# A change to a kernel

A Trainium2 kernel in raw Bass. Each change is traced through the code before it is run; then its result is given, and at the end why.

## The inputs

From the reference program:

~~~python
D_MODEL = 1024
BATCH = 1
SEQ = 256
DEPTH = 1
MEM_LEN = 256
D_MIX = D_MODEL
SSD_DIM = D_MIX // 2
SSD_HEAD_DIM = 64
SSD_HEADS = SSD_DIM // SSD_HEAD_DIM
SSD_GROUPS = 2
SSD_STATE = 64
CONV_K = 4
CHUNK = 128
SB_DIM = D_MIX - SSD_DIM
SB_HEAD_DIM = 64
SB_HEADS = SB_DIM // SB_HEAD_DIM
Q_BLOCK = 128
XA_HEADS = 4
XA_HEAD_DIM = 128
XA_DIM = XA_HEADS * XA_HEAD_DIM
D_FF = 4 * D_MODEL
EPS = 1e-5
GN = SSD_GROUPS * SSD_STATE
CONV_DIM = SSD_DIM + 2 * GN
IN_DIM = SSD_DIM + CONV_DIM + SSD_HEADS + 3 * SB_DIM
DEPTH_2 = 2
N_MIXERS = 2
N_CONV_LAYERS = (DEPTH_2 + N_MIXERS - 1) // N_MIXERS
N_NSA_LAYERS = DEPTH_2 // N_MIXERS
CONV_WIDTH = 31
N_HEADS = 16
HEAD_DIM = 64
N_KV = 4
GROUP = N_HEADS // N_KV
ROT_DIM = HEAD_DIM // 4
ROPE_THETA = 500000.0
CMP_LEN = 32
CMP_STRIDE = 16
CMP_HIDDEN = 256
SEL_LEN = 64
SEL_TOPK = 16
WINDOW = 512
D_FF_2 = 2816
FFN_CONV_WIDTH = 3
EPS_2 = 1e-6
PROJ_SIZES = (N_HEADS * HEAD_DIM,) + (N_KV * HEAD_DIM,) * 6 + (3 * N_HEADS,)
def setup_inputs(seed=0):
    out = dict(first_inputs(seed))
    for name, value in second_inputs(seed + 1).items():
        if name != "x":
            out[name + "_2"] = value
    return out
def setup_inputs(seed=0):
    import zlib
    import numpy as np
    out = dict(_drawn_inputs(seed))
    spreads = {}
    factors = {'conv_b': 3.416,
     'ssd_norm_g': 4.237,
     'sb_norm_g': 4.076,
     'norm_xa_g': 8.0,
     'norm_mem_g': 8.0,
     'norm_ff_g': 3.09,
     'conv_b_pw1_2': 3.88,
     'conv_ln_b_2': 4.075,
     'nsa_q_norm_2': 8.0,
     'nsa_kc_norm_2': 8.0,
     'nsa_ks_norm_2': 8.0,
     'nsa_kw_norm_2': 8.0,
     'nsa_pe_k_2': 8.0,
     'ffn_b_dw_2': 4.377}
    for name, (base, spread) in spreads.items():
        noise = np.random.default_rng([zlib.crc32(name.encode()), seed]).standard_normal(out[name].shape)
        drawn = base * np.exp(spread * noise) if base else spread * noise
        out[name] = __import__('jax').numpy.asarray(drawn.astype(out[name].dtype))
    for name, factor in factors.items():
        out[name] = (out[name] * factor).astype(out[name].dtype)
    return out
~~~

## The kernel

This version passes the check below. Parts that the changes do not touch are left out, as marked.

~~~python
from contextlib import ExitStack
import numpy as np
import concourse.bass as bass
from concourse import mybir
P = 128
T = 256
TT = T // P
D = 1024
KD = D // P
CH = 1024
RAW = 6
SPL = 4
AHEAD = 3
# ... lines 14 to 17 left out
UP_TILES = 2816 // P
CONV_W = 31
PE_TAPS = 12
N_CMP = (T - 32) // 16 + 1
# ... lines 22 to 32 left out
START = {}
_n = 0
for _name, _count in LAYERS:
    START[_name] = _n
# ... lines 37 to 65 left out
NORMS = ["mix", "mem", "ssd", "sb", "xa", "ff", "final", "mix2_0", "ln", "ffn2_0", "mix2_1", "ffn2_1"]
NORM = {n: i for i, n in enumerate(NORMS)}
# ... lines 68 to 81 left out
def program(nc, x_d, mem_d, stream_d, vec_d, const_d, small_d, out_d):
    stack = ExitStack()
    with stack:
        def sb(name, shape, dt=F32, where=stack):
            return where.enter_context(nc.sbuf_tensor(name, shape, dt))
        sems = {}
        def sem(name):
            if name not in sems:
                sems[name] = stack.enter_context(nc.semaphore(name))
            return sems[name]
        X = sb("X", [P, KD, T])
        G = sb("G", [P, KD, T])
        GY = sb("GY", [P, KD, T])
        SQ = sb("SQ", [P, KD, T])
# ... lines 96 to 98 left out
        WH, WL = sb("WH", [P, SPL, CH], F32R), sb("WL", [P, SPL, CH], F32R)
        VEC = sb("VEC", [P, N_VEC])
        CON = sb("CON", [P, N_CONST])
        SML = sb("SML", [P, N_SMALL])
# ... lines 103 to 109 stand in the diff
            inner.close()
            return got
        A = group([("XP", [P, 6, T + 4], F32), ("CV", [P, 6, T], F32), ("XB", [P, 6, T], F32),
# ... lines 113 to 120 left out
        XP, CV, XB, ZT, QT, KT, V, MEM = (A[n] for n in ("XP", "CV", "XB", "ZT", "QT", "KT", "V", "MEM"))
        MK, MV, DTR, DT, DTE, AN, EAL = (A[n] for n in ("MK", "MV", "DTR", "DT", "DTE", "AN", "EAL"))
# ... lines 123 to 137 left out
        C = group([("GU", [P, 2, T], F32), ("UH", [P, 2, T], F32R), ("UL", [P, 2, T], F32R),
                   ("TA", [P, 2, T], F32), ("AP_", [P, 2, T + 2], F32), ("CA", [P, 2, T], F32),
# ... lines 140 to 151 stand in the diff
        acc = stack.enter_context(nc.psum_tensor("acc", [P, 2, 512], F32))
        big = stack.enter_context(nc.psum_tensor("big", [P, 4, 512], F32))
        mis = stack.enter_context(nc.psum_tensor("mis", [P, 2, 512], F32))
        raw_loaded = [sem(f"raw_loaded{i}") for i in range(RAW)]
        w_high, w_low_dve, w_low_pool, w_used = sem("w_high"), sem("w_low_dve"), sem("w_low_pool"), sem("w_used")
        acc_free = sem("acc_free")
        gx_ready, xh_ready, xl_ready = sem("gx_ready"), sem("xh_ready"), sem("xl_ready")
        gy_ready, yh_ready, yl_ready = sem("gy_ready"), sem("yh_ready"), sem("yl_ready")
        sq_ready, nps_ready, rstd_ready = sem("sq_ready"), sem("nps_ready"), sem("rstd_ready")
        dve_chain, act_chain, pool_chain = sem("dve_chain"), sem("act_chain"), sem("pool_chain")
        def vec(name, i=0):
            return VEC[:, VCOL[name] + i:VCOL[name] + i + 1]
        def con(name, a=0, b=None):
            w = dict(CONSTS)[name]
            return CON[:, CCOL[name] + a:CCOL[name] + (w if b is None else b)]
        def small(name):
            return SML[:, SCOL[name]:SCOL[name] + dict(SMALLS)[name]]
        last_chunk = min(N_CHUNKS, {1: START["w_out"] + 8, 2: START["ff"], 3: START["pw1"], 4: START["ffn0"],
                                    5: START["nsa_kc"], 6: START["ffn1"]}.get(UPTO, N_CHUNKS))
        TILE = {}
        n = 0
# ... lines 173 to 179 stand in the diff
            return START["ff"] + (0 if j == 0 else 2 * j - 1)
        def ff_down(j):
# ... lines 182 to 184 left out
        class Chain:
            def __init__(self, eng, sem_):
                self.eng, self.sem, self.base, self.k, self.turn, self.per = eng, sem_, 0, 0, None, 0
            def add(self, ins):
                self.k += 1
                ins.then_inc(self.sem, 1)
                return self.value()
# ... lines 192 to 194 left out
            def link(self, ins):
                self.eng.wait_ge(self.sem, self.add(ins))
# ... lines 197 to 208 left out
            def to(self, n):
                while self.issued < min(n, last_chunk):
                    self.one(0, 0, self.issued)
                    self.issued += 1
# ... lines 213 to 218 left out
        XSTAT = DSX[:, :].rearrange("p (s a t) -> p s a t", s=3, a=2)
# ... lines 220 to 236 left out
            return XB[:, 2 * (h % 2):2 * (h % 2) + 2, :]
        def XO(h):
# ... lines 239 to 246 stand in the diff
        SC, PC = (GY[:, i:i + 2, :].rearrange("p k (a n) -> p (k a) n", n=16) for i in (0, 2))
        HREP = GY[:, 4:6, :].rearrange("p s (h m) -> p s h m", h=2)
        OT = GY[:, 6:8, :].rearrange("p s (t f) -> p s t f", t=2)
        OB = KCV[:, 0:2, :].rearrange("p s (b t f) -> p s b t f", b=2, t=2)
        QR, RH, SH, LH, T1, T2 = (HS[:, i] for i in range(6))
        PP = CBUF.rearrange("p a g t -> p (a g t)")[:, 0:1536].rearrange("p (s b n) -> p s b n", s=2, b=2)
        PT = HS.rearrange("p a b t -> p (a b t)")[:, 0:1536].rearrange("p (s b n) -> p s b n", s=2, b=2)
        NORMED = 12
        N_HEADS2 = 16
        def normed_chunk(n):
# ... lines 257 to 263 stand in the diff
                    pe.wait_ge(sem("hrs_done"), n)
                w = T if n < NORMED else 60
                pe.matmul(mis[:, 0, 0:w], con("block_ones"), SH[:, n % 2, 0:w], start=True, stop=True,
                          skip_group_check=True).then_inc(sem("hn_ps"), 1)
            def rotate(n):
                pe.wait_ge(sem("hqn_done"), n + 1)
                if n >= 1:
                    pe.wait_ge(sem("hrot_read"), n)
                x = KN[:, n % 2] if n < 4 else QN[:, n - 4]
                pe.matmul(mis[:, 1, 0:T], con("rope"), x, start=True, stop=True,
                          skip_group_check=True).then_inc(sem("rope_ps"), 1)
# ... lines 275 to 282 stand in the diff
                                    small("w_gate")[:, k * 48:k * 48 + 48], start=k == 0, stop=k == KD - 1,
                                    skip_group_check=True)
            ins.then_inc(sem("gate_ps"), 1)
# ... lines 286 to 308 stand in the diff
                                        small("cv_w2")[:, P * ht:P * ht + P], start=ht == 0, stop=ht == 1,
# ... lines 310 to 326 stand in the diff
                    tile(normed_chunk(n), normed_tile(n), XH, XL)
                if 1 <= n <= NORMED:
# ... lines 329 to 337 left out
            pe.wait_ge(sem("pc_done"), 1)
            for s_ in range(2):
                for tt in range(TT):
                    ins = pe.transpose(big[:, 2, s_ * T + tt * P:s_ * T + tt * P + P],
                                       PC.rearrange("p (t j) n -> p t (j n)", t=2)[:, tt, s_ * P:s_ * P + P], con("ident"))
# ... lines 343 to 358 stand in the diff
                ins.then_inc(sem("at_s"), 1)
# ... lines 360 to 368 left out
            def outputs(hh):
# ... lines 370 to 374 left out
                for br in range(2):
# ... lines 376 to 384 stand in the diff
                o, q = acc[:, 1, 0:T], slice(32 * (j % 4), 32 * (j % 4) + 32)
                if j >= 1:
                    pe.wait_ge(yl_ready, Y_BASE["nsa"] + j)
                pe.matmul(o, VB[q, j // 4, :], PCT[q, j // 4, :], start=True, stop=False, skip_group_check=True)
                pe.wait_ge(sem("at_ot"), 2 * j + 2)
                for tt in range(TT):
                    ins = pe.matmul(o[:, tt * P:tt * P + P], OT[:, j % 2, tt, :], con("ident"), start=False, stop=tt == 1,
                                    skip_group_check=True)
                ins.then_inc(sem("at_pair"), 1)
            pe.wait_ge(acc_free, TILE["nsa_out"])
# ... lines 395 to 403 left out
        def act_nsa(act, ch, sp, rstd):
            link = ch.link
            def square(n, ready):
                act.wait_ge(acc_free, ready)
                act.activation(SH[:, n % 2], QR[:, n % 2], ACT.Square).then_inc(sem("hsq_done"), 1)
            def head_rstd(n):
# ... lines 410 to 414 left out
                act.activation(RH[:, n % 2, 0:w], LH[:, n % 2, 0:w], ACT.Exp, scale=-0.5).then_inc(sem("hrs_done"), 1)
# ... lines 416 to 424 stand in the diff
                act.wait_ge(acc_free, TILE["nsa_kc"] + 2 * kv + 2)
                for gp in range(2):
                    src = KCV[64 * gp:64 * gp + 64, 2 * kv:2 * kv + 2, :]
                    dst = CBUF[:, kv].rearrange("p (b a) t -> p b a t", a=2)[:, :, gp, :]
                    act.dma_start(dst[0:64], src).then_inc(sem(f"cbuf_loaded{kv}"), 16)
                    act.dma_start(dst[64:128, :, 0:T - 1], src[:, :, 1:T]).then_inc(sem(f"cbuf_loaded{kv}"), 16)
            def z_high(kv):
                act.wait_ge(sem("zf_done"), kv + 1)
                act.activation(ZH[:, kv], ZF[:, kv], ACT.Copy).then_inc(sem("zh_done"), 1)
            for n in range(NORMED + 1):
# ... lines 435 to 441 left out
                if n == 3:
                    z_high(1)
                    sp.to(START["nsa_q"] + AHEAD)
                if n == 5:
# ... lines 446 to 456 stand in the diff
            act.activation(SC[:, :, 0:N_CMP], SC[:, :, 0:N_CMP], ACT.Exp).then_inc(sem("sc_exp"), 1)
            sp.to(START["nsa_out"] + AHEAD)
            act.wait_ge(sem("pct_ps"), 1)
            act.activation(PCT.rearrange("p s t -> p (s t)"), big[:, 2, :], ACT.Copy).then_inc(sem("pct_done"), 1)
            for i in range(N_HEADS2 + 3):
                if 1 <= i <= N_HEADS2:
# ... lines 463 to 465 left out
                    act.activation(PT[:, (i - 1) % 2, 0, :], mis[:, 0, 0:384], ACT.Copy).then_inc(sem("at_pt_act"), 1)
                if i < N_HEADS2:
# ... lines 468 to 470 left out
                    for br in range(2):
                        for tt, (a, b) in enumerate(((0, P), (P, P + T))):
                            ins = act.activation(PP[:, i % 2, br, a:b], big[:, 2 * (i % 2) + br, a:b], ACT.Exp,
                                                 bias=RM3[:, i % 2, br, tt:tt + 1],
# ... lines 475 to 482 left out
        def dve_nsa(dve, ch, sp, used, scaled, rstd_done):
            link = ch.link
            link(dve.tensor_scalar(GQ8[:, 0:1], vec("q_g"), 0.125, None, ALU.mult))
            link(dve.tensor_copy(IDR[:, :], con("ident")))
            dve.tensor_copy(NCR[:, :], con("neg_causal")).then_inc(sem("consts_rounded"), 1)
            rstd_done("mix2_1")
            for i in range(4):
                sp.to(START["nsa_kc"] + i + 1 + AHEAD)
                used(START["nsa_kc"] + i)
                scaled(KCV[:, i], TILE["nsa_kc"] + i, wait=False)
            def normed(n):
                dve.wait_ge(sem("hrs_done"), n + 1)
                x = KN[:, n % 2] if n < 4 else QN[:, n - 4]
                g = vec("ks_g") if n < 2 else vec("kw_g") if n < 4 else GQ8[:, 0:1]
# ... lines 497 to 508 stand in the diff
                for a in range(2):
                    x = CBUF[:, kv, :, 16 * a:16 * a + 240].rearrange("p g (n b two) -> p b g n two", b=8, two=2)[:, :, :, :, 0]
                    v = VEC[:, VCOL[pe_] + 8 * a:VCOL[pe_] + 8 * a + 8].unsqueeze(2).unsqueeze(2).broadcast_to([P, 8, 4, N_CMP])
                    last = ch.add(dve.tensor_tensor(ZF[:, kv, 8 * a:8 * a + 8, :].rearrange("p b (g n) -> p b g n", g=4),
                                                    x, v, ALU.add))
                dve.wait_ge(dve_chain, last)
                dve.sem_inc(sem("zf_done"), 1)
            def z_low(kv):
# ... lines 517 to 550 stand in the diff
            for n in range(NORMED + 2):
                if n < NORMED:
                    sp.to(normed_chunk(n) + 1 + AHEAD)
                    used(normed_chunk(n))
                    if n >= 2:
                        dve.wait_ge(sem("hqn_done"), n - 1)
                        dve.wait_ge(sem("hsq_done"), n - 1)
# ... lines 558 to 572 left out
                if n == 7:
# ... lines 574 to 614 stand in the diff
                    dve.wait_ge(sem("at_s"), i + 1)
# ... lines 616 to 622 left out
                if 1 <= i <= N_HEADS2:
# ... lines 624 to 630 left out
                    dve.tensor_copy(PT[:, hh % 2, 1, :], mis[:, 1, 0:384]).then_inc(sem("at_pt_dve"), 1)
# ... lines 632 to 635 left out
                if 2 <= i <= N_HEADS2 + 1:
                    hh = i - 2
                    ob = OB[:, hh % 2]
                    dve.wait_ge(sem("at_o"), hh + 1)
# ... lines 640 to 646 stand in the diff
                    j = (i - 4) // 2
                    dve.wait_ge(yh_ready, Y_BASE["nsa"] + j + 1)
                    dve.tensor_tensor(YL[:, j], acc[:, 1, 0:T], YH[:, j].bitcast(F32), ALU.subtract).then_inc(yl_ready, 1)
                if 2 <= i <= N_HEADS2 + 1:
# ... lines 651 to 653 left out
                    dve.wait_ge(sem("at_scaled"), hh + 1)
# ... lines 655 to 667 stand in the diff
        def _(sp):
# ... lines 669 to 693 left out
        def _(pe):
            def chunk_ready(c):
                pe.wait_ge(w_low_dve, c + 1)
                pe.wait_ge(w_low_pool, c + 1)
            def acc_ready(t):
                pe.wait_ge(acc_free, t - 1)
            def three(out, slot, cols, hi, lo, start, stop, n=P):
                wh, wl = WH[:, slot, cols:cols + n], WL[:, slot, cols:cols + n]
                pe.matmul(out, wh, hi, start=start, stop=False, skip_group_check=True)
                pe.matmul(out, wh, lo, start=False, stop=False, skip_group_check=True)
                return pe.matmul(out, wl, hi, start=False, stop=stop, skip_group_check=True)
            def sum_square(name, k):
                n = SQ_COUNT.get(name, 8)
                pe.wait_ge(sq_ready, SQ_BASE[name] + k + 1)
                ins = pe.matmul(mis[:, 0, 0:T], con("ones"), SQ[:, k], start=k == 0, stop=k == n - 1,
                                skip_group_check=True)
                if k == n - 1:
                    ins.then_inc(nps_ready, 1)
# ... lines 712 to 722 stand in the diff
                bank = t % 2 if bank is None else bank
                chunk_ready(c)
                if not first:
                    acc_ready(t)
                for k in range(KD):
# ... lines 728 to 730 left out
                    if k == KD - 1:
                        ins.then_inc(w_used, 1)
                    if norm is not None:
                        sum_square(norm, k)
            def token_major(c0, t0, hi, lo, halfway=None):
                acc_ready(t0)
                acc_ready(t0 + 1)
                for i in range(4):
                    c = c0 + i
                    chunk_ready(c)
                    for k in range(2):
                        kk = 2 * i + k
                        wh, wl = (w[:, c % SPL, k * 512:k * 512 + 512] for w in (WH, WL))
# ... lines 744 to 749 left out
                    ins.then_inc(w_used, 1)
# ... lines 751 to 754 left out
            pe.wait_ge(sem("small_loaded"), 16)
# ... lines 756 to 764 stand in the diff
                    tile(START[name] + j, TILE[name] + j, XH, XL)
            token_major(START["v"], TILE["v"], XH, XL)
            for tt in range(TT):
                for k in range(KD):
                    ins = pe.matmul(mis[:, 1, tt * 8:tt * 8 + 8], G[:, k, tt * P:tt * P + P],
                                    small("w_dt")[:, k * 8:k * 8 + 8], start=k == 0, stop=k == KD - 1,
                                    skip_group_check=True)
# ... lines 772 to 786 left out
            pe.transpose(big[:, 3, 256:384], XB[:, 4, 0:P], con("ident")).then_inc(sem("bt_ps"), 1)
# ... lines 788 to 965 left out
            def ffn(i):
# ... lines 967 to 978 left out
                pe.wait_ge(u_low, base_u + UP_TILES)
                c = C0 + 3 * UP_TILES - 1
                wide(c, c % SPL, (UP_TILES - 1) % 2, False, True)
# ... lines 982 to 988 stand in the diff
                return
            ffn(1)
        @block.scalar
        def _(act):
            ch = Chain(act, act_chain)
            link = ch.link
            def high(turn, per, cs):
                act.wait_ge(raw_loaded[cs % RAW], plus(turn, 16 * per // RAW, 16 * (cs // RAW + 1)))
                if cs >= SPL:
                    act.wait_ge(w_used, plus(turn, per, cs - SPL + 1))
                act.activation(WH[:, cs % SPL], WR[:, cs % RAW], ACT.Copy).then_inc(w_high, 1)
# ... lines 1000 to 1007 left out
            def rstd(name, out):
                act.wait_ge(nps_ready, NORM[name] + 1)
                e = con("eps", int(NORM[name] > NORM["final"]), int(NORM[name] > NORM["final"]) + 1)
                link(act.activation(LNV[:, :], mis[:, 0, 0:T], ACT.Ln, bias=e, scale=1.0 / NORM_DIM.get(name, D)))
                act.activation(out[:, :], LNV[:, :], ACT.Exp, scale=-0.5).then_inc(rstd_ready, 1)
# ... lines 1013 to 1017 left out
            prep("mix")
            sp.to(2)
# ... lines 1020 to 1028 stand in the diff
                act.activation(SQ[:, k], MEM[:, k], ACT.Square).then_inc(sq_ready, 1)
            sp.to(4 + AHEAD)
            rstd("mem", RS2)
            for j in range(6):
                act.wait_ge(sem("cv_done"), j + 1)
                act.activation(XB[:, j], CV[:, j], ACT.Silu).then_inc(sem("xb_done"), 1)
# ... lines 1035 to 1038 left out
            act.wait_ge(acc_free, TILE["z"] + 4)
            act.activation(ZT[:, :, :], ZT[:, :, :], ACT.Silu).then_inc(sem("z_silu"), 1)
# ... lines 1041 to 1214 left out
        def _(dve):
# ... lines 1216 to 1226 left out
            def used(c, turn=0, per=0):
                dve.wait_ge(w_used, plus(turn, per, c + 1))
# ... lines 1229 to 1260 left out
            for j in range(4):
# ... lines 1262 to 1264 left out
                dve.scalar_tensor_tensor(QT[:, j], acc[:, t % 2, 0:T], 0.125, RS[:, :], ALU.mult,
                                         ALU.mult).then_inc(acc_free, 1)
# ... lines 1267 to 1269 left out
                                         ALU.mult).then_inc(gy_ready, 1)
            for j in range(4):
# ... lines 1272 to 1277 stand in the diff
                scaled(ZT[:, j], TILE["z"] + j, wait=False)
# ... lines 1279 to 1291 stand in the diff
                                     ALU.min).then_inc(sem("dtr_done"), 1)
# ... lines 1293 to 1297 left out
            dve.sem_inc(sem("an_done"), 1)
            dve.tensor_copy(ABC.rearrange("p c h l -> p (c h) l"),
                            AN.rearrange("p c h -> p (c h)").unsqueeze(2).broadcast_to([P, 16, P])).then_inc(
# ... lines 1301 to 1494 left out
            for j in range(KD + 1):
                even, odd = (CX[:, j], CB[:, j % 2]) if j < KD else (None, None)
                for n in range(CONV_W - PE_TAPS):
                    i = PE_TAPS + n
                    if j < KD:
# ... lines 1500 to 1505 left out
                        else:
                            dve.wait_ge(dve_chain, before)
                            before, last = last, ch.add(dve.scalar_tensor_tensor(o, x, w, o, ALU.mult, ALU.add))
# ... lines 1509 to 1662 left out
                pool.tensor_tensor(DG[:, j % 2], con("ident").unsqueeze(1).broadcast_to([P, PE_TAPS, P]),
                                   w.unsqueeze(2).broadcast_to([P, PE_TAPS, P]), ALU.mult).then_inc(sem("diagonals"), 1)
# ... lines 1665 to 1705 left out
def _outer(w, tiles):
    k = w.shape[0] // P
    return w.reshape(k, P, tiles, P).transpose(2, 1, 0, 3).reshape(tiles, P, k * P)
def _token(w):
    return w.reshape(4, 2, P, 512).transpose(0, 2, 1, 3).reshape(4, P, CH)
# ... lines 1711 to 1720 left out
    half = 8
# ... lines 1722 to 1739 left out
    return np.concatenate([np.asarray(parts[n], f) for n, _ in CONSTS], axis=1)
def kernel(**inputs):
# ... lines 1742 to 1746 left out
    nsa = np.split(a["nsa_w_in_2"][0], list(np.cumsum([1024] + [256] * 6)), axis=1)
    order = [h for s in range(2) for i in range(4) for h in (8 * s + i, 8 * s + 4 + i)]
    heads = np.concatenate([np.arange(64 * h, 64 * h + 64) for h in order])
# ... lines 1750 to 1757 left out
    def ffn(w_up, w_down):
        up, down = _outer(w_up, 2 * UP_TILES), _rows(w_down)
        steps = [up[0:1], up[UP_TILES:UP_TILES + 1]]
        for j in range(1, UP_TILES):
# ... lines 1762 to 1775 stand in the diff
        return w.reshape(w.shape[0], tiles, P).transpose(2, 1, 0).reshape(P, -1)
# ... lines 1777 to 1815 left out
~~~

## The check

Each version is built for the chip and then run in the instruction-level simulator with its race detector on. The run must end, and the outputs must be finite and agree with the reference within bounds. A version can fail by a data race, a semaphore race, a deadlock, NaN or inf, wrong values, a read of memory that it has not written, or a refusal by the build. The simulator fills memory that was never written with NaN and refuses most reads of bytes that still belong to an earlier tile.

## Change 1, to the kernel above

~~~diff
--- before.py
+++ after.py
@@ -103,7 +103,7 @@
         LNV = sb("LNV", [P, T])
         RS = sb("RS", [P, T])
         RS2 = sb("RS2", [P, T])
-        RST = sb("RST", [P, 2, TT])
+        RST = sb("RST", [P, TT])
         def group(specs):
             inner = ExitStack()
             got = {n: sb(n, s, dt, inner) for n, s, dt in specs}
@@ -140,12 +140,12 @@
                    ("SA", [P, 2, T], F32), ("VA", [P, 2, T], F32)])
         GU, UH, UL, TA, APD, CA, SA, VA = (C[n] for n in ("GU", "UH", "UL", "TA", "AP_", "CA", "SA", "VA"))
         E = group([("HS", [P, 6, 2, T], F32),
-                   ("QN", [P, 8, T], F32), ("QP", [P, 8, T], F32), ("KN", [P, 2, T], F32), ("KP", [P, 4, T], F32),
+                   ("QN", [P, 8, T], F32), ("QP", [P, 8, T], F32), ("KN", [P, 2, T], F32), ("KZ", [P, 2, 4, T], F32),
                    ("KCV", [P, 4, T], F32), ("CBUF", [P, 2, 4, T], F32),
-                   ("NV", [P, TT, 512], F32), ("GT", [P, TT, 48], F32),
+                   ("NV", [P, TT, 512 + 64], F32), ("GT", [P, TT, 48], F32),
                    ("ZF", [P, 2, 16, 60], F32),
-                   ("H1", [P, 2, 2, 60], F32),
-                   ("KC", [P, 3, 60], F32), ("VB", [P, 2, P], F32), ("GQ8", [P, 2], F32),
+                   ("H1T", [P, 2, T], F32), ("H1", [P, 2, 60], F32), ("KB", [P, 2, P], F32),
+                   ("KC", [P, 60], F32), ("VB", [P, 2, P], F32), ("GQ8", [P, 2], F32),
                    ("CM", [P, 4, 32], F32),
                    ("PCT", [P, 2, T], F32), ("RM", [P, 2, 6, 4], F32), ("RM3", [P, 2, 2, 3], F32),
                    ("IDR", [P, P], F32R), ("NCR", [P, P], F32R)])
@@ -173,7 +173,7 @@
         for name, count in [("xbc", 6), ("q", 4), ("k", 4), ("z", 4), ("v", 2), ("mem_k", 4), ("mem_v", 2), ("seg", 4),
                             ("w_out", 8), ("xq", 4), ("xo", 8), ("ff", FF_TILES), ("pw1", 16), ("pw2", 8),
                             ("ffn0", 2 * UP_TILES), ("nsa_kc", 2), ("nsa_vc", 2), ("nsa_ks", 2), ("nsa_kw", 2),
-                            ("ck_w1", 2), ("cv_w1", 2), ("nsa_q", 8), ("nsa_v", 2), ("nsa_out", 8), ("ffn1", 2 * UP_TILES)]:
+                            ("ck_w1", 1), ("cv_w1", 1), ("nsa_q", 8), ("nsa_v", 2), ("nsa_out", 8), ("ffn1", 2 * UP_TILES)]:
             TILE[name] = n
             n += count
         def ff_up(j):
@@ -239,8 +239,8 @@
             return (big[:, 3, 0:T], mis[:, 1, 0:T])[h % 2]
         def XPT(h):
             return CV[:, 2 * (h % 2):2 * (h % 2) + 2, :]
-        HS, QN, QP, KN, KP, KCV, CBUF, NV, GT = (E[n] for n in ("HS", "QN", "QP", "KN", "KP", "KCV", "CBUF", "NV", "GT"))
-        ZF, H1, KC, VB, GQ8 = (E[n] for n in ("ZF", "H1", "KC", "VB", "GQ8"))
+        HS, QN, QP, KN, KZ, KCV, CBUF, NV, GT = (E[n] for n in ("HS", "QN", "QP", "KN", "KZ", "KCV", "CBUF", "NV", "GT"))
+        ZF, H1T, H1, KB, KC, VB, GQ8 = (E[n] for n in ("ZF", "H1T", "H1", "KB", "KC", "VB", "GQ8"))
         ZH, ZL = (y.rearrange("p k t -> p (k t)")[:, 0:1920].rearrange("p (s b n) -> p s b n", s=2, b=16)
                   for y in (YH, YL))
         CM, PCT, RM, RM3, IDR, NCR = (E[n] for n in ("CM", "PCT", "RM", "RM3", "IDR", "NCR"))
@@ -257,7 +257,7 @@
             return START["nsa_ks"] + n if n < 4 else START["nsa_q"] + n - 4
         def normed_tile(n):
             return TILE["nsa_ks"] + n if n < 4 else TILE["nsa_q"] + n - 4
-        def pe_nsa(pe, tile, token_major, three, sum_rows, chunk_ready, acc_ready):
+        def pe_nsa(pe, tile, token_major, three, rstd_columns, chunk_ready, acc_ready):
             def head_sums(n):
                 pe.wait_ge(sem("hsq_done"), n + 1)
                 if n >= 1:
@@ -275,8 +275,7 @@
             for i in range(4):
                 tile(START["nsa_kc"] + i, TILE["nsa_kc"] + i, XH, XL, base=(xl_ready, 8 * PREP["mix2_1"]) if i == 0 else None,
                      norm="mix2_1" if i == 0 else None)
-                if i == 0:
-                    sum_rows(big[:, 2, 0:2])
+            rstd_columns(big[:, 2, 0:2], "mix2_1")
             for tt in range(TT):
                 for k in range(KD):
                     ins = pe.matmul(big[:, 3, 64 * tt:64 * tt + 48], G[:, k, tt * P:tt * P + P],
@@ -286,23 +285,30 @@
             def compress():
                 for kv in range(2):
                     pe.wait_ge(sem("zl_done"), kv + 1)
-                    for ht in range(2):
-                        t = TILE["ck_w1"] + 2 * kv + ht
-                        acc_ready(t)
-                        for a in range(2):
-                            c = START["ck_w1"] + 4 * kv + 2 * ht + a
-                            chunk_ready(c)
-                            for b in range(8):
-                                ins = three(acc[:, t % 2, 0:60], c % SPL, b * P, ZH[:, kv, 8 * a + b, :],
-                                            ZL[:, kv, 8 * a + b, :], a == 0 and b == 0, a == 1 and b == 7)
-                            ins.then_inc(w_used, 1)
+                    t = TILE["ck_w1"] + kv
+                    acc_ready(t)
+                    for i in range(4):
+                        c = START["ck_w1"] + 4 * kv + i
+                        chunk_ready(c)
+                        for b in range(4):
+                            kb = 4 * i + b
+                            o = acc[0:60, t % 2, 0:T]
+                            wh, wl = (w[:, c % SPL, b * T:b * T + T] for w in (WH, WL))
+                            pe.matmul(o, ZH[:, kv, kb], wh, start=kb == 0, stop=False, skip_group_check=True)
+                            pe.matmul(o, ZH[:, kv, kb], wl, start=False, stop=False, skip_group_check=True)
+                            ins = pe.matmul(o, ZL[:, kv, kb], wh, start=False, stop=kb == 15, skip_group_check=True)
+                        ins.then_inc(w_used, 1)
             def compress_out():
-                pe.wait_ge(sem("h1_done"), 1)
+                pe.wait_ge(sem("h1t_done"), 1)
+                for i in range(4):
+                    ins = pe.transpose(big[:, 0, P * i:P * i + 60], H1T[0:60, i // 2, P * (i % 2):P * (i % 2) + P],
+                                       con("ident")[0:60, 0:60])
+                ins.then_inc(sem("h1_ps"), 1)
+                pe.wait_ge(sem("hrep_done"), 1)
                 for ht in range(2):
-                    ins = pe.matmul(big[:, 0, 0:60], small("ck_w2")[:, P * ht:P * ht + P], H1[:, 0, ht, :], start=ht == 0,
+                    ins = pe.matmul(big[:, 2, 0:60], small("ck_w2")[:, P * ht:P * ht + P], H1[:, ht, :], start=ht == 0,
                                     stop=ht == 1, skip_group_check=True)
                 ins.then_inc(sem("kc_ps"), 1)
-                pe.wait_ge(sem("hrep_done"), 1)
                 for s_ in range(2):
                     for ht in range(2):
                         ins = pe.matmul(big[:, 1, P * s_:P * s_ + P], HREP[:, s_, ht, :],
@@ -310,17 +316,13 @@
                                         skip_group_check=True)
                 ins.then_inc(sem("vb_ps"), 1)
             def cmp_scores():
-                pe.wait_ge(sem("kc_done"), 1)
+                pe.wait_ge(sem("kb_done"), 4)
                 pe.wait_ge(sem("vb_done"), 1)
                 pe.wait_ge(sem("hqn_done"), NORMED)
-                for e in range(2):
-                    half = slice(64 * e, 64 * e + 64)
-                    for tt in range(TT):
-                        for j in range(8):
-                            g = 2 * (j // 4) + e
-                            at = (tt * 8 + j) * 16
-                            ins = pe.matmul(big[:, e, at:at + N_CMP], QN[half, j, tt * P:tt * P + P],
-                                            KC[half, 2, 15 * g:15 * g + 15], start=True, stop=True, skip_group_check=True)
+                for tt in range(TT):
+                    for j in range(8):
+                        ins = pe.matmul(big[:, tt, 32 * j:32 * j + P], QN[:, j, tt * P:tt * P + P], KB[:, j // 4, :],
+                                        start=True, stop=True, skip_group_check=True)
                 ins.then_inc(sem("sc_ps"), 1)
             for n in range(NORMED + 2):
                 if n < NORMED:
@@ -343,16 +345,16 @@
             ins.then_inc(sem("pct_ps"), 1)
             pe.wait_ge(sem("pct_done"), 1)
             pe.wait_ge(sem("consts_rounded"), 1)
-            pe.wait_ge(sem("hp_done"), NORMED)
+            pe.wait_ge(sem("hp_done"), 8)
+            pe.wait_ge(sem("kz_done"), 8)
             def scores(hh):
                 j, e = hh // 2, hh % 2
-                half = slice(64 * e, 64 * e + 64)
                 if hh >= 2:
                     pe.wait_ge(sem("at_exp"), hh - 1)
                 for br in range(2):
-                    o, k = big[:, 2 * e + br, :], KP[half, 2 * br + j // 4, :]
-                    pe.matmul(o[:, 0:P], QP[half, j, 0:P], k[:, 0:P], start=True, stop=True, skip_group_check=True)
-                    pe.matmul(o[:, P:P + T], QP[half, j, P:T], k, start=False, stop=True, skip_group_check=True)
+                    o, k = big[:, 2 * e + br, :], KZ[:, e, 2 * br + j // 4, :]
+                    pe.matmul(o[:, 0:P], QP[:, j, 0:P], k[:, 0:P], start=True, stop=True, skip_group_check=True)
+                    pe.matmul(o[:, P:P + T], QP[:, j, P:T], k, start=False, stop=True, skip_group_check=True)
                     ins = pe.matmul(o[:, 0:384].rearrange("p (c n) -> p c n", c=3)[:, 0:3:2, :], IDR[:, :],
                                     NCR[:, :].unsqueeze(1).broadcast_to([P, 2, P]), start=False, stop=True,
                                     skip_group_check=True)
@@ -376,9 +378,9 @@
                     for tt in range(TT):
                         for m in range(tt + 1):
                             b = tt + m
-                            ins = pe.matmul(acc[:, 0, (2 * br + tt) * 64:(2 * br + tt) * 64 + 64],
+                            ins = pe.matmul(acc[:, 0, (2 * br + tt) * P:(2 * br + tt) * P + P],
                                             PT[:, hh % 2, br, b * P:b * P + P],
-                                            NV[:, m, 256 * br + 64 * g:256 * br + 64 * g + 64], start=m == 0, stop=m == tt,
+                                            NV[:, m, 128 * g + 64 * br:128 * g + 64 * br + P], start=m == 0, stop=m == tt,
                                             skip_group_check=True)
                 ins.then_inc(sem("at_o"), 1)
             def pair(j):
@@ -416,9 +418,6 @@
             act.preload_act_table_set("natural_log_exp_and_others")
             sp.to(START["nsa_kc"] + 1 + AHEAD)
             rstd("mix2_1", RS)
-            act.wait_ge(sem("rst_ps"), 2)
-            link(act.activation(RST[:, 1, :], big[:, 2, 0:2], ACT.Ln, bias=con("eps", 1, 2), scale=1.0 / D))
-            act.activation(RST[:, 0, :], RST[:, 1, :], ACT.Exp, scale=-0.5).then_inc(sem("rst_done"), 1)
             for kv in range(2):
                 for i in range(2):
                     sp.to(START["nsa_kc"] + 2 * kv + i + 1 + AHEAD)
@@ -446,11 +445,10 @@
                     act.wait_ge(sem("gate_done2"), 1)
                     act.activation(GT[:, :, :], GT[:, :, :], ACT.Sigmoid).then_inc(sem("gates"), 1)
                     act.wait_ge(acc_free, TILE["nsa_q"])
-                    act.activation(H1.rearrange("p a b n -> p (a b n)"), H1.rearrange("p a b n -> p (a b n)"),
-                                   ACT.Silu).then_inc(sem("h1_done"), 1)
+                    act.activation(H1T[0:60], H1T[0:60], ACT.Silu).then_inc(sem("h1t_done"), 1)
                     act.preload_act_table_set("natural_log_exp_and_others")
             act.wait_ge(sem("kc_copied"), 1)
-            act.activation(SH[:, NORMED % 2, 0:60], KC[:, 0, :], ACT.Square).then_inc(sem("hsq_done"), 1)
+            act.activation(SH[:, NORMED % 2, 0:60], KC[:, :], ACT.Square).then_inc(sem("hsq_done"), 1)
             head_rstd(NORMED)
             sp.to(START["nsa_v"] + 2 + 4)
             act.wait_ge(sem("sc_in"), 1)
@@ -497,12 +495,18 @@
                 dve.scalar_tensor_tensor(x, QR[:, n % 2], g, RH[:, n % 2], ALU.mult, ALU.mult).then_inc(sem("hqn_done"), 1)
             def rotated(n):
                 x = KN[:, n % 2] if n < 4 else QN[:, n - 4]
-                if n >= 2:
-                    dve.wait_ge(sem("hp_done"), n - 1)
+                if n >= 6:
+                    dve.wait_ge(sem("hp_done"), n - 5)
                 dve.wait_ge(sem("hqn_done"), n + 1)
                 link(dve.tensor_tensor(T1[:, n % 2], x, con("cos"), ALU.mult))
                 dve.wait_ge(sem("rope_ps"), n + 1)
                 dve.tensor_tensor(T2[:, n % 2], mis[:, 1, 0:T], con("sin"), ALU.mult).then_inc(sem("hrot_read"), 1)
+                if n < 4:
+                    dve.wait_ge(sem("hrot_read"), n + 1)
+                    dve.wait_ge(sem("kz_zero"), 1)
+                    for e in range(2):
+                        h = slice(64 * e, 64 * e + 64)
+                        dve.tensor_tensor(KZ[h, e, n], T1[h, n % 2], T2[h, n % 2], ALU.add).then_inc(sem("kz_done"), 1)
             def positions(kv):
                 dve.wait_ge(sem(f"cbuf_loaded{kv}"), 64)
                 pe_ = "pe_k" if kv == 0 else "pe_v"
@@ -517,34 +521,38 @@
                 dve.wait_ge(sem("zh_done"), kv + 1)
                 dve.tensor_tensor(ZL[:, kv], ZF[:, kv], ZH[:, kv].bitcast(F32), ALU.subtract).then_inc(sem("zl_done"), 1)
             def gate_inputs():
+                dve.wait_ge(sem("rst_ps"), 2)
+                link(dve.tensor_copy(RST[:, :], big[:, 2, 0:2]))
                 dve.wait_ge(sem("gate_ps"), 1)
-                dve.wait_ge(sem("rst_done"), 2)
                 for tt in range(TT):
-                    last = ch.add(dve.tensor_scalar(GT[:, tt], big[:, 3, 64 * tt:64 * tt + 48], RST[:, 0, tt:tt + 1], None,
+                    last = ch.add(dve.tensor_scalar(GT[:, tt], big[:, 3, 64 * tt:64 * tt + 48], RST[:, tt:tt + 1], None,
                                                     ALU.mult))
                 dve.wait_ge(dve_chain, last)
                 dve.sem_inc(sem("gate_done2"), 1)
+                link(dve.memset(NV[:, :, 512:576], 0.0))
+                link(dve.memset(KB[:, :, :], 0.0))
                 link(dve.memset(HREP[:, :, :, :], 0.0))
                 link(dve.memset(PC[:, :, :], 0.0))
             def hidden_tiles():
-                for i in range(4):
-                    c, t = START["ck_w1"] + 2 * i, TILE["ck_w1"] + i
-                    sp.to(c + 1 + AHEAD)
-                    sp.to(c + 2 + AHEAD)
-                    used(c + 1)
-                    dve.tensor_copy(H1[:, i // 2, i % 2, :], acc[:, t % 2, 0:60]).then_inc(acc_free, 1)
+                for kv in range(2):
+                    c, t = START["ck_w1"] + 4 * kv, TILE["ck_w1"] + kv
+                    sp.to(c + 4 + AHEAD)
+                    used(c + 3)
+                    dve.tensor_copy(H1T[0:60, kv], acc[0:60, t % 2, 0:T]).then_inc(acc_free, 1)
             def compressed():
-                dve.wait_ge(sem("h1_done"), 1)
+                dve.wait_ge(sem("h1_ps"), 1)
+                h1 = big[:, 0, :].rearrange("p (v t n) -> p v t n", v=2, t=2)
+                ch.add(dve.tensor_copy(H1[:, :, :], h1[:, 0, :, 0:60]))
                 for s_ in range(2):
                     for ht in range(2):
                         o = HREP[:, s_, ht, :].rearrange("p (i e n) -> p i e n", i=4, e=2)[:, :, :, 0:N_CMP]
-                        x = H1[:, 1, ht, 30 * s_:30 * s_ + 30].rearrange("p (e n) -> p e n", e=2).unsqueeze(1).broadcast_to(
+                        x = h1[:, 1, ht, 30 * s_:30 * s_ + 30].rearrange("p (e n) -> p e n", e=2).unsqueeze(1).broadcast_to(
                             [P, 4, 2, N_CMP])
                         last = ch.add(dve.tensor_copy(o, x))
                 dve.wait_ge(dve_chain, last)
                 dve.sem_inc(sem("hrep_done"), 1)
                 dve.wait_ge(sem("kc_ps"), 1)
-                dve.tensor_copy(KC[:, 0, :], big[:, 0, 0:60]).then_inc(sem("kc_copied"), 1)
+                dve.tensor_copy(KC[:, :], big[:, 2, 0:60]).then_inc(sem("kc_copied"), 1)
                 dve.wait_ge(sem("vb_ps"), 1)
                 dve.tensor_tensor(VB[:, :, :], big[:, 1, 0:T].rearrange("p (s d) -> p s d", s=2),
                                   con("v_mask").unsqueeze(1).broadcast_to([P, 2, P]), ALU.mult).then_inc(sem("vb_done"), 1)
@@ -574,41 +582,37 @@
                     compressed()
             dve.wait_ge(sem("hrs_done"), NORMED + 1)
             dve.wait_ge(sem("kc_copied"), 1)
-            dve.scalar_tensor_tensor(KC[:, 2, :], KC[:, 0, :], vec("kc_g"), RH[:, NORMED % 2, 0:60], ALU.mult,
-                                     ALU.mult).then_inc(sem("kc_done"), 1)
+            for s_ in range(2):
+                for e in range(2):
+                    h, g = slice(64 * e, 64 * e + 64), 2 * s_ + e
+                    dve.scalar_tensor_tensor(KB[h, s_, 16 * e:16 * e + N_CMP], KC[h, 15 * g:15 * g + 15], vec("kc_g")[h],
+                                             RH[h, NORMED % 2, 15 * g:15 * g + 15], ALU.mult,
+                                             ALU.mult).then_inc(sem("kb_done"), 1)
             sp.to(START["nsa_v"] + 2 + 4)
             dve.wait_ge(sem("sc_ps"), 1)
-            tj = lambda x: x.rearrange("p (t j) n -> p t j n", t=2)
-            for e in range(2):
-                s_ = SC[:, 16 * e:16 * e + 16, 0:N_CMP]
-                link(dve.tensor_tensor(tj(s_), big[:, e, 0:T].rearrange("p (t j n) -> p t j n", t=2, j=8)[:, :, :, 0:N_CMP],
-                                       con("cmp_neg").rearrange("p (t n) -> p t n", t=2)[:, :, 0:N_CMP].unsqueeze(2)
-                                       .broadcast_to([P, 2, 8, N_CMP]), ALU.add))
             s_all = SC[:, :, 0:N_CMP]
+            by_tile = s_all.rearrange("p (t h) n -> p t h n", t=2)
+            mask = lambda name: con(name).rearrange("p (t n) -> p t n", t=2)[:, :, 0:N_CMP].unsqueeze(2).broadcast_to(
+                [P, 2, 16, N_CMP])
+            link(dve.tensor_tensor(by_tile, big[:, 0:2, 0:T].rearrange("p t (h n) -> p t h n", h=16)[:, :, :, 0:N_CMP],
+                                   mask("cmp_neg"), ALU.add))
             link(dve.tensor_reduce(CM[:, 0, :], s_all, AX, ALU.max))
             link(dve.tensor_tensor(s_all, s_all, CM[:, 0, :].unsqueeze(2).broadcast_to([P, 32, N_CMP]), ALU.subtract))
             dve.sem_inc(sem("sc_in"), 1)
             dve.wait_ge(sem("sc_exp"), 1)
-            for e in range(2):
-                s_ = tj(SC[:, 16 * e:16 * e + 16, 0:N_CMP])
-                link(dve.tensor_tensor(s_, s_, con("cmp_01").rearrange("p (t n) -> p t n", t=2)[:, :, 0:N_CMP].unsqueeze(2)
-                                       .broadcast_to([P, 2, 8, N_CMP]), ALU.mult))
+            link(dve.tensor_tensor(by_tile, by_tile, mask("cmp_01"), ALU.mult))
             link(dve.tensor_reduce(CM[:, 1, :], s_all, AX, ALU.add))
             link(dve.tensor_scalar(CM[:, 1, :], CM[:, 1, :], 1e-30, None, ALU.max))
             link(dve.reciprocal(CM[:, 2, :], CM[:, 1, :]))
             dve.wait_ge(sem("gates"), 1)
-            for e in range(2):
-                gate = GT.rearrange("p t (j x) -> p t j x", x=6)[:, :, :, 3 * e]
-                link(dve.tensor_tensor(CM[:, 3, 16 * e:16 * e + 16].rearrange("p (t j) -> p t j", t=2),
-                                       CM[:, 2, 16 * e:16 * e + 16].rearrange("p (t j) -> p t j", t=2), gate, ALU.mult))
-                o = PC.rearrange("p (m e) n -> p m e n", e=2)[:, :, e, 0:N_CMP]
-                link(dve.tensor_tensor(o, SC[:, 16 * e:16 * e + 16, 0:N_CMP],
-                                       CM[:, 3, 16 * e:16 * e + 16].unsqueeze(2).broadcast_to([P, 16, N_CMP]), ALU.mult))
-            dve.sem_inc(sem("pc_done"), 1)
+            gate = GT.rearrange("p t (h x) -> p (t h) x", x=3)[:, :, 0]
+            link(dve.tensor_tensor(CM[:, 3, :], CM[:, 2, :], gate, ALU.mult))
+            dve.tensor_tensor(PC[:, :, 0:N_CMP], s_all, CM[:, 3, :].unsqueeze(2).broadcast_to([P, 32, N_CMP]),
+                              ALU.mult).then_inc(sem("pc_done"), 1)
             sp.to(START["nsa_out"] + AHEAD)
             used(START["nsa_v"] + 3)
             for tt in range(TT):
-                dve.tensor_scalar(NV[:, tt], acc[:, (TILE["nsa_v"] + tt) % 2, :], RST[:, 0, tt:tt + 1], None,
+                dve.tensor_scalar(NV[:, tt, 0:512], acc[:, (TILE["nsa_v"] + tt) % 2, :], RST[:, tt:tt + 1], None,
                                   ALU.mult).then_inc(acc_free, 1)
             for i in range(N_HEADS2 + 3):
                 if i < N_HEADS2:
@@ -640,7 +644,7 @@
                     if i > N_HEADS2:
                         dve.wait_ge(dve_chain, scales)
                     dve.tensor_tensor(ob.rearrange("p b t f -> p (b t) f"),
-                                      acc[:, 0, 0:T].rearrange("p (a f) -> p a f", a=4),
+                                      acc[:, 0, :].rearrange("p (a f) -> p a f", a=4)[:, :, 0:64],
                                       RM[:, hh % 2, 2, :].unsqueeze(2).broadcast_to([P, 4, 64]),
                                       ALU.mult).then_inc(sem("at_scaled"), 1)
                 if i >= 4 and i % 2 == 0:
@@ -655,13 +659,12 @@
                     dve.tensor_tensor(OT[:, j % 2, :, 64 * e:64 * e + 64], ob[:, 0], ob[:, 1],
                                       ALU.add).then_inc(sem("at_ot"), 1)
         def pool_nsa(pool, sp):
-            for n in range(NORMED):
-                if n == 2:
-                    sp.to(START["nsa_q"] + AHEAD)
+            pool.memset(KZ[:, :, :, :], 0.0).then_inc(sem("kz_zero"), 1)
+            sp.to(START["nsa_q"] + AHEAD)
+            for n in range(4, NORMED):
                 sp.to(normed_chunk(n) + 1 + AHEAD)
                 pool.wait_ge(sem("hrot_read"), n + 1)
-                o = KP[:, n] if n < 4 else QP[:, n - 4]
-                pool.tensor_tensor(o, T1[:, n % 2], T2[:, n % 2], ALU.add).then_inc(sem("hp_done"), 1)
+                pool.tensor_tensor(QP[:, n - 4], T1[:, n % 2], T2[:, n % 2], ALU.add).then_inc(sem("hp_done"), 1)
             sp.to(START["nsa_out"] + AHEAD)
         block = stack.enter_context(nc.Block())
         @block.sync
@@ -712,11 +715,11 @@
             def sum_squares(name):
                 for k in range(SQ_COUNT.get(name, 8)):
                     sum_square(name, k)
-            def sum_rows(out):
+            def rstd_columns(out, name):
+                pe.wait_ge(rstd_ready, NORM[name] + 1)
                 for tt in range(TT):
-                    for k in range(KD):
-                        ins = pe.matmul(out[:, tt:tt + 1], SQ[:, k, tt * P:tt * P + P], con("ones", 0, 1),
-                                        start=k == 0, stop=k == KD - 1, skip_group_check=True)
+                    ins = pe.matmul(out[:, tt:tt + 1], RS[:, tt * P:tt * P + P], con("ident", 0, 1), start=True, stop=True,
+                                    skip_group_check=True)
                 ins.then_inc(sem("rst_ps"), 1)
             def tile(c, t, hi, lo, base=None, slot=None, bank=None, first=False, norm=None):
                 slot = c % SPL if slot is None else slot
@@ -756,9 +759,8 @@
             for j in range(6):
                 c = START["xbc"] + j
                 tile(c, j, XH, XL, base=xl0 if j == 0 else None, first=j < 2, norm="mix" if j == 0 else None)
-                if j == 0:
-                    sum_rows(mis[:, 1, 16:18])
                 if j == 3:
+                    rstd_columns(mis[:, 1, 16:18], "mix")
                     sum_squares("mem")
             for name in ("q", "k", "z"):
                 for j in range(4):
@@ -982,7 +984,7 @@
             ffn(0)
             if UPTO <= 5:
                 return
-            pe_nsa(pe, tile, token_major, three, sum_rows, chunk_ready, acc_ready)
+            pe_nsa(pe, tile, token_major, three, rstd_columns, chunk_ready, acc_ready)
             for j in range(KD):
                 tile(START["nsa_out"] + j, TILE["nsa_out"] + j, YH, YL, base=(yl_ready, Y_BASE["nsa"]) if j == 0 else None)
             if UPTO <= 6:
@@ -1020,9 +1022,6 @@
             act.wait_ge(sem("mem_loaded"), 16)
             act.wait_ge(sem("const_loaded"), 16)
             rstd("mix", RS)
-            act.wait_ge(sem("rst_ps"), 1)
-            link(act.activation(RST[:, 1, :], mis[:, 1, 16:18], ACT.Ln, bias=con("eps", 0, 1), scale=1.0 / D))
-            act.activation(RST[:, 0, :], RST[:, 1, :], ACT.Exp, scale=-0.5).then_inc(sem("rst_done"), 1)
             link(act.activation(EAL[:, :], VEC[:, VCOL["a_log"]:VCOL["a_log"] + 8], ACT.Exp))
             sp.to(3)
             for k in range(KD):
@@ -1272,6 +1271,8 @@
                 sp.to(START["k"] + j + 1 + AHEAD)
                 used(START["k"] + j)
                 scaled(KT[:, j], TILE["k"] + j, wait=False)
+            dve.wait_ge(sem("rst_ps"), 1)
+            link(dve.tensor_copy(RST[:, :], mis[:, 1, 16:18]))
             for j in range(4):
                 sp.to(START["z"] + j + 1 + AHEAD)
                 used(START["z"] + j)
@@ -1279,13 +1280,12 @@
             for i in range(4):
                 sp.to(START["v"] + i + 1 + AHEAD)
             used(START["v"] + 3)
-            dve.wait_ge(sem("rst_done"), 1)
             for tt in range(TT):
-                dve.tensor_scalar(V[:, tt], acc[:, (TILE["v"] + tt) % 2, :], RST[:, 0, tt:tt + 1], None,
+                dve.tensor_scalar(V[:, tt], acc[:, (TILE["v"] + tt) % 2, :], RST[:, tt:tt + 1], None,
                                   ALU.mult).then_inc(acc_free, 1)
             dve.wait_ge(sem("dt_ps"), 1)
             for tt in range(TT):
-                ins = dve.scalar_tensor_tensor(DTR[:, tt], mis[:, 1, tt * 8:tt * 8 + 8], RST[:, 0, tt:tt + 1],
+                ins = dve.scalar_tensor_tensor(DTR[:, tt], mis[:, 1, tt * 8:tt * 8 + 8], RST[:, tt:tt + 1],
                                                VEC[:, VCOL["dt_bias"]:VCOL["dt_bias"] + 8], ALU.mult, ALU.add)
                 link(ins)
             dve.scalar_tensor_tensor(DTE[:, :, :], DTR[:, :, :], -1.0, DTR[:, :, :], ALU.mult,
@@ -1762,14 +1762,15 @@
             steps += [up[j:j + 1], up[UP_TILES + j:UP_TILES + j + 1], down[j - 1:j]]
         return np.concatenate(steps + [down[UP_TILES - 1:]])
     def cmp_w1(w):
-        return w.reshape(2, 8, P, 2, P).transpose(3, 0, 2, 1, 4).reshape(4, P, CH)
+        return w.reshape(4, 4, P, 256).transpose(0, 2, 1, 3).reshape(4, P, CH)
+    values = np.stack([nsa[4].reshape(D, 4, 64), nsa[6].reshape(D, 4, 64)], axis=2).reshape(D, 512)
     stream = [_outer(xbc, 6), _outer(q, 4), _outer(k, 4), _outer(z, 4), _token(v), _outer(a["w_xk"][0], 4),
               _token(a["w_xv"][0]), _outer(a["w_out"][0], 8), _outer(a["w_xq"][0], 4),
               _outer(a["w_xo"][0], 8).reshape(4, 2, P, 512).transpose(0, 2, 1, 3).reshape(4, P, CH),
               ff(a["w_ff1"][0], a["w_ff2"][0]), _outer(pw1[:, gate_then_a], 16), _outer(a["conv_w_pw2_2"][0], 8),
               ffn(a["ffn_w_up_2"][0], a["ffn_w_down_2"][0]),
               _outer(nsa[1], 2), _outer(nsa[2], 2), _outer(nsa[3], 2), _outer(nsa[5], 2), cmp_w1(a["nsa_ck_w1_2"][0]),
-              cmp_w1(a["nsa_cv_w1_2"][0]), _outer(nsa[0][:, heads], 8), _token(np.concatenate([nsa[4], nsa[6]], axis=1)),
+              cmp_w1(a["nsa_cv_w1_2"][0]), _outer(nsa[0][:, heads], 8), _token(values),
               _outer(a["nsa_w_out_2"][0][heads], 8), ffn(a["ffn_w_up_2"][1], a["ffn_w_down_2"][1])]
     stream = np.concatenate(stream)
     def taps(w, tiles):
~~~

### Trace

1. Hunks in order.
- RST: [P,2,TT] to [P,TT].
- E group: KP out, KZ in; NV gains 64 columns; H1T and KB added; H1 and KC shrink.
- TILE: ck_w1 and cv_w1 drop from 2 to 1.
- `sum_rows` becomes `rstd_columns` (RS against one identity column).
- `compress`: ZH/ZL stationary, weights moving, out acc[0:60].
- `compress_out`: four transposes into big bank 0, kc in bank 2.
- `cmp_scores`: KB moving, 128 wide. `scores`: KZ. `outputs`: 128 wide.
- Act: rst_done blocks removed; Silu on H1T.
- DVE: KZ adds, RST copies, memsets of NV and KB, hidden_tiles, compressed, KB, the softmax layout, PC, NV.
- Pool: memset KZ; adds only for n=4..11.
- Host: cmp_w1 and `values` order.

2. Space. E new: HS 12288, QN and QP 16384, KN 2048, KZ 8192, KCV 4096, CBUF 8192, NV 4608, GT 384, ZF 7680, H1T 2048, H1 480, KB 1024, KC 240, VB 1024, GQ8 8, CM 512, PCT 2048, RM and RM3 240, IDR and NCR 1024: 72520 bytes, 6720 more than before. The groups overlay one another because `inner.close()` frees each. The sizes of A, CON, VEC and SML are left out, so the total cannot be formed; this remains an open risk, not a finding.

3. `rstd_columns` for "mix". It waits rstd_ready >= 1, which Act gives after `rstd("mix", RS)`; that needs nps_ready 1 from j=0, while PE is at j=3. Could PE block Act? Act's path to that line needs only tile j=0 and loads, so no cycle. Value: sum over k of RS[k,m]*ident[k,0] = RS[0,m], and every row of RS is equal since the norm matmul uses "ones". `sum_squares("mem")` then writes mis bank 0 after Act's read of it, ordered by the same rstd_ready.

4. DVE reads mis[:,1,16:18] after rst_ps 1. Does PE write that bank (the dt columns 0..15) meanwhile? Dt follows `token_major(START["v"]...)`, whose acc_ready(19) needs acc_free >= 18. TILE v = 6+4+4+4 = 18, so all z tiles are evacuated, and those come after the linked copy. Ordered.

5. "mix2_1": index 10, wait rstd_ready 11, output big bank 2; the gates use bank 3. DVE waits rst_ps 2, links the copy, then scales GT. RST has only DVE writers and readers here. The later PE write of bank 2 (kc) waits h1t_done, which Act gives after gate_done2, after the copy. A left-out wait on rst_done cannot be excluded; none is printed.

6. Compress. cmp_w1 reshape(4,4,P,256).transpose(0,2,1,3): chunk i, partition p, column b*256+h holds row 512i+128b+p. kb=4i+b matches the former 8a+b order. First trip kb=0 start=True; last kb=15 stop=True. Output [60,256] is 1024 bytes, in one bank. Tile t: kv=0 TILE ck_w1, kv=1 the next; DVE increments acc_free twice, so `acc_free, TILE["nsa_q"]` is met. nsa_v uses `(TILE["nsa_v"] + tt) % 2` on both sides.

7. Can `sp.to(c + 4 + AHEAD)` hang? kv=0 takes DVE through chunk ck+6, whose high part needs w_used >= ck+3: PE must finish ck..ck+2, which needs no acc release from this tile. kv=1 reaches nsa_q+2, needing w_used >= nsa_q-1, inside PE's kv=1 loop, whose acc_ready needs tiles only up to t-2. The old code reached the same final bound. No cycle is visible; z_low's call site is left out.

8. compress_out. Transposes of H1T[0:60], identity [60,60], output [128,60] at 0,128,256,384. DVE views bank 0 as (v t n), i=2v+t, which agrees. PE waits hrep_done before kc; DVE waits h1_ps before hrep. H1's `ch.add` precedes `last`, so the chain wait covers it. While DVE reads kc in bank 2, PE writes bank 1. H1T rows 60..127 are never read.

9. KB. The memset is linked in gate_inputs; four writes give kb_done 4, with KB, KC, gain and RH all on the same 64-partition half. cmp_scores writes 32j..32j+127: j=0 covers 0..127, j=1 overwrites from 32, j=7 ends at 351. The Trainium skill's tensor engine page states that matmuls complete in program order, so each j's 32 columns survive. Head e sits at 32j+16e, zero elsewhere, so the full contraction isolates the halves. DVE's earlier reads of banks 0 and 1 precede vb_done and kb_done.

10. Softmax layout: SC index 16t+2j+e; big reads (h n) with h=2j+e. Gate index (t h), x=0, agrees with the former 6j+3e. PC had index 2(8t+j)+e, the same. The PSUM operand spans two banks, one tensor input from PSUM: legal.

11. KZ. n=0,1 are ks and n=2,3 are kw, matching 2*br+j//4. Each n adds two halves: kz_done reaches 8. Unwritten halves are zero by Pool, and DVE waits kz_zero. T1/T2 slots: n=2 rewrites slot 0 after the n=0 adds; `link` on T1 for n=1 lies between and waits for a later instruction of the same in-order engine. n=6 waits hp_done 1 (Pool's n=4), n=11 waits 6; PE waits 8 = 12-4. Counts agree.

12. `pool.memset(KZ...)` has no wait of its own. KZ lies at E bytes 30720..38911. Group C, live in ffn(0), is 7*2048+2064 = 16400 bytes, so it ends below. Earlier groups' readers (conv work) feed ffn(0)'s PE chunks. Pool's lows reuse WL slots that PE must have consumed, so Pool's progress through ffn(0) carries that order. The Pool lines for ffn(0) are left out, so this is not fully closed.

13. outputs: columns 128g+64br..+127, last 448..575; 512..575 are zeroed by a linked memset. `values` stacks nsa[4], nsa[6] per group, so br=0 and 1 pick the right 64. The result fills 4*128 = 512 columns of bank 0, and DVE reads 0:64 of each. The groups run one after another, so a start clearing the bank's bits hurts no open sum (the skill's PSUM page).

14. Weighing. No printed line yields a certain fault. Remaining risks are SBUF space, the ordering of the early KZ memset, and unseen uses of removed names. The riskiest access is that memset; C's end at about 16400 against KZ's start at 30720 separates it from ffn(0). The forecast is a pass.

Verdict before the run: it passes the check (chance of passing: 75 in 100).

### Result

The version passed the check.

## Why change 1 passed

A near version failed with a data race:

~~~text
RaceCondition: Serialization hazard (Pool instruction with Q7 core 4 writing SBUF partitions 64-79 then Pool instruction with Q7 core 0 writing SBUF partitions 64-79): the earlier instruction is Pool instruction #342 and engine Pool is only synchronized with Pool instructions through #332 when the current instruction issues; two Q7 cores both reading, or both writing, the same 16 SBUF partitions at the same time can corrupt data and hang the Pool engine (seen on trn2 hardware). Make the Pool engine wait for the earlier instruction's completion before it issues the current one.
Earlier instruction:
[cut]
~~~

From that version to this one (the hunks that bear on the fault; one other is left out):

~~~diff
--- before.py
+++ after.py
@@ -348,6 +346,6 @@
             pe.wait_ge(sem("pct_done"), 1)
             pe.wait_ge(sem("consts_rounded"), 1)
-            pe.wait_ge(sem("hp_done"), rotated_count(NORMED))
-            pe.wait_ge(sem("kz_zero"), 2)
+            pe.wait_ge(sem("hp_done"), 8)
+            pe.wait_ge(sem("kz_done"), 8)
             def scores(hh):
                 j, e = hh // 2, hh % 2
@@ -498,10 +496,16 @@
             def rotated(n):
                 x = KN[:, n % 2] if n < 4 else QN[:, n - 4]
-                if n >= 2:
-                    dve.wait_ge(sem("hp_done"), rotated_count(n - 1))
+                if n >= 6:
+                    dve.wait_ge(sem("hp_done"), n - 5)
                 dve.wait_ge(sem("hqn_done"), n + 1)
                 link(dve.tensor_tensor(T1[:, n % 2], x, con("cos"), ALU.mult))
                 dve.wait_ge(sem("rope_ps"), n + 1)
                 dve.tensor_tensor(T2[:, n % 2], mis[:, 1, 0:T], con("sin"), ALU.mult).then_inc(sem("hrot_read"), 1)
+                if n < 4:
+                    dve.wait_ge(sem("hrot_read"), n + 1)
+                    dve.wait_ge(sem("kz_zero"), 1)
+                    for e in range(2):
+                        h = slice(64 * e, 64 * e + 64)
+                        dve.tensor_tensor(KZ[h, e, n], T1[h, n % 2], T2[h, n % 2], ALU.add).then_inc(sem("kz_done"), 1)
             def positions(kv):
                 dve.wait_ge(sem(f"cbuf_loaded{kv}"), 64)
@@ -656,17 +660,10 @@
                                       ALU.add).then_inc(sem("at_ot"), 1)
         def pool_nsa(pool, sp):
-            for e in range(2):
-                pool.memset(KZ[64 * (1 - e):64 * (1 - e) + 64, e], 0.0).then_inc(sem("kz_zero"), 1)
-            for n in range(NORMED):
-                if n == 2:
-                    sp.to(START["nsa_q"] + AHEAD)
+            pool.memset(KZ[:, :, :, :], 0.0).then_inc(sem("kz_zero"), 1)
+            sp.to(START["nsa_q"] + AHEAD)
+            for n in range(4, NORMED):
                 sp.to(normed_chunk(n) + 1 + AHEAD)
                 pool.wait_ge(sem("hrot_read"), n + 1)
-                if n < 4:
-                    for e in range(2):
-                        h = slice(64 * e, 64 * e + 64)
-                        pool.tensor_tensor(KZ[h, e, n], T1[h, n % 2], T2[h, n % 2], ALU.add).then_inc(sem("hp_done"), 1)
-                else:
-                    pool.tensor_tensor(QP[:, n - 4], T1[:, n % 2], T2[:, n % 2], ALU.add).then_inc(sem("hp_done"), 1)
+                pool.tensor_tensor(QP[:, n - 4], T1[:, n % 2], T2[:, n % 2], ALU.add).then_inc(sem("hp_done"), 1)
             sp.to(START["nsa_out"] + AHEAD)
         block = stack.enter_context(nc.Block())
~~~

The easiest break was Pool's work on `KZ`. The rule comes from the message: two Q7 cores both writing the same 16 partitions need the earlier Pool instruction's completion first. The GPSIMD page supplies the background that consecutive Pool instructions are no barrier between cores. Cores count from an operand's start partition.

In the message, core 4 then core 0 write partitions 64-79: an instruction starting at 0 and reaching past 64, then one starting at 64. The near version has two such starts, `pool.memset(KZ[64 * (1 - e):64 * (1 - e) + 64, e], 0.0)` with e=0 and `pool.tensor_tensor(KZ[h, e, n], ...)` with e=1. Which one met #342 is not named. #342 is likely full-width Pool work, whose lines are left out.

Here `pool.memset(KZ[:, :, :, :], 0.0)` and `pool.tensor_tensor(QP[:, n - 4], ...)` span all 128 partitions from 0, so each core keeps its own 16. The half-partition adds run on DVE, behind `dve.wait_ge(sem("kz_zero"), 1)`, and PE waits `kz_done` 8, from four n times two halves. The kernel before the change likewise wrote full-width `KP[:, n]` on Pool.

On a chip. No chip run of this version is shown, and a pass in the simulator leaves that open.

The trace in hindsight. The forecast was right. Steps 11 and 12 came nearest: 11 counts `kz_done` 8 and `hp_done` 8 correctly, and 12 singles out the `KZ` memset that has no wait of its own, which 14 calls the riskiest access. But 12 asks only about older data and other engines' readers. It never compares the start partitions of neighbouring Pool instructions, which is what separates this version from the near one. Step 12's order through ffn(0) is a guess on left-out Pool lines, and steps 2, 5 and 7 leave space, an unseen `rst_done` wait and z_low's call site open. The pass settles for this build and simulator that the space fits, that no such wait hangs and that the memset is ordered.

To carry over. When a change gives Pool an operand starting at a partition other than 0, compare its Q7 core-to-partition map with the preceding Pool instructions, and look for a completion wait wherever different cores meet the same 16 partitions.
